# A change to a kernel

A Trainium2 kernel in raw Bass. Each change is traced through the code before it is run; then its result is given, and at the end why.

## The inputs

From the reference program:

~~~python
D_MODEL = 1024
BATCH = 1
SEQ = 256
DEPTH = 2
F32 = jnp.float32
EPS = 1e-6
MEM_LEN = 256
MAX_POS_OFFSET = 1024
SSM_WIDTH = 512
SSM_GROUP = 16
SSM_GROUPS = SSM_WIDTH // SSM_GROUP
SSM_STATE = 64
DT_MIN = 1e-3
DT_MAX = 1e-1
ATT_HEAD_DIM = 64
ATT_SLOTS = 4
DIL_PAIRS = ((128, 1), (512, 4), (2048, 16))
N_DIL = len(DIL_PAIRS)
ATT_HEADS = ATT_SLOTS * N_DIL
ATT_WIDTH = ATT_HEADS * ATT_HEAD_DIM
ATT_OUT = ATT_SLOTS * ATT_HEAD_DIM
BLOCK = 128
ROPE_THETA = 10000.0
X_HEADS = 4
X_HEAD_DIM = 128
X_WIDTH = X_HEADS * X_HEAD_DIM
N_BRANCH = 3
IN_COLS = SSM_WIDTH + 3 * ATT_WIDTH + X_WIDTH + N_BRANCH * D_MODEL
D_FF = 2816
N_EXPERTS = 8
TOP_K = 2
D_FF_EXPERT = 3584
N_DENSE = (DEPTH + 1) // 2
N_MOE = DEPTH // 2
kernel_name = 'hybrid_s5_dilated_memory_moe_block'
~~~

The reference program's inputs, by name, type and shape:

~~~text
x: float32 [1, 256, 1024]
mem: float32 [1, 256, 1024]
positions: int32 [1, 256]
norm_mix: float32 [2, 1024]
w_in: float32 [2, 1024, 6400]
ssm_a_re: float32 [2, 32, 64]
ssm_a_im: float32 [2, 32, 64]
ssm_log_dt: float32 [2, 32]
ssm_b_re: float32 [2, 32, 64, 16]
ssm_b_im: float32 [2, 32, 64, 16]
ssm_c_re: float32 [2, 32, 16, 64]
ssm_c_im: float32 [2, 32, 16, 64]
ssm_d: float32 [2, 512]
ssm_w_glu: float32 [2, 512, 1024]
w_ssm_out: float32 [2, 512, 1024]
att_q_norm: float32 [2, 64]
att_k_norm: float32 [2, 64]
w_att_out: float32 [2, 256, 1024]
norm_mem: float32 [2, 1024]
w_mem_kv: float32 [2, 1024, 1024]
mem_q_norm: float32 [2, 128]
mem_k_norm: float32 [2, 128]
w_mem_out: float32 [2, 512, 1024]
w_o: float32 [2, 1024, 1024]
norm_ffn: float32 [2, 1024]
ffn_w_gate: float32 [1, 1024, 2816]
ffn_w_up: float32 [1, 1024, 2816]
ffn_w_down: float32 [1, 2816, 1024]
moe_w_router: float32 [1, 1024, 8]
moe_w_gate: float32 [1, 8, 1024, 3584]
moe_w_up: float32 [1, 8, 1024, 3584]
moe_w_down: float32 [1, 8, 3584, 1024]
~~~

## The kernel

This version passes the check below. Parts that the changes do not touch are left out, as marked.

~~~python
import math
from contextlib import ExitStack
import numpy as np
import concourse.bass as bass
from concourse import mybir
F32 = mybir.dt.float32
F32R = mybir.dt.float32r
I32 = mybir.dt.int32
ALU = mybir.AluOpType
ACT = mybir.ActivationFunctionType
AX = mybir.AxisListType
P = 128
BANK = 512
# ... lines 14 to 21 left out
def decoder_trunk(nc, x_in, mem_in, positions, norm_mix, w_in, a_re, a_im, log_dt, b_re, b_im,
# ... lines 23 to 25 left out
    _, SEQ, D = x_in.shape
    MEM = mem_in.shape[1]
    L = norm_mix.shape[0]
    C = SEQ // P
    KD = D // P
    COLS = w_in.shape[2]
    GROUPS, STATE = a_re.shape[1:]
    GCH = b_re.shape[3]
    SSM = GROUPS * GCH
    KS = SSM // P
    NJ = GROUPS * STATE // P
    HD = g_q.shape[1]
# ... lines 38 to 41 left out
    HEADS = NG * SLOTS
    AW = HEADS * HD
    XD = g_mq.shape[1]
    XW = w_mem_kv.shape[2] // 2
    XH = XW // XD
    Q0, K0, V0, MQ0, GATE0 = SSM, SSM + AW, SSM + 2 * AW, SSM + 3 * AW, SSM + 3 * AW + XW
# ... lines 48 to 51 left out
    TILE = 2048
    KT = TILE // BANK
# ... lines 54 to 56 left out
    KV_TILES, IN_FULL = 4, COLS // BANK
# ... lines 58 to 66 left out
    def sem(name):
        if name not in sems:
            sems[name] = ctx.enter_context(nc.semaphore(name))
        return sems[name]
    def buffers(stack):
        return lambda name, shape, dt=F32: stack.enter_context(nc.sbuf_tensor(name, shape, dt))
    with ctx:
        sb = buffers(ctx)
        ps = ctx.enter_context(nc.psum_tensor("ps", [P, 8, BANK], F32))
# ... lines 76 to 81 left out
        hT = sb("hT", [P, KD, SEQ])
# ... lines 83 to 87 left out
        before = sb("before", [P, P])
# ... lines 89 to 98 left out
        dsk = sb("dsk", [P, L, KS])
# ... lines 100 to 107 left out
        uT = mb("uT", [P, KS, SEQ])
        gT = mb("gT", [P, KS, SEQ])
# ... lines 110 to 113 left out
        cT = mb("cT", [P, NJ, 2, 2 * GCH])
# ... lines 115 to 179 left out
        def flat(t):
            names = "abcd"[:len(t.shape) - 1]
            return t[:].rearrange(f"p {' '.join(names)} -> p ({' '.join(names)})")
# ... lines 183 to 192 left out
        soT = uT
        xT = "xT"
        oatt = z[:, :, Q0:Q0 + SLOTS * HD]
        oT = hT
        omem = z[:, :, MQ0:MQ0 + XW]
        omT = gT
        sig = z[:, :, K0:K0 + SSM]
        merged = h
        b_raw = z[:, 1, GATE0:GATE0 + 2 * NJ * GCH].rearrange("p (r j c) -> p r j c", r=2, j=NJ)
        b_bar = z[:, 1, GATE0 + 512:GATE0 + 512 + 2 * NJ * 2 * GCH].rearrange(
            "p (r j c) -> p r j c", r=2, j=NJ)
        b_tmp = z[:, 0, GATE0 + 1024:GATE0 + 1024 + NJ * GCH].rearrange("p (j c) -> p j c", j=NJ)
        b_tmp2 = z[:, 0, GATE0 + 1280:GATE0 + 1280 + NJ * GCH].rearrange("p (j c) -> p j c", j=NJ)
        sp16 = z[0:NJ, 0, GATE0 + 1536:GATE0 + 1536 + 12 * P].rearrange("j (i s) -> j i s", i=12)
        c_raw = z[:, 0, GATE0:GATE0 + 2 * 4 * P].rearrange("p (r q s) -> p r q s", r=2, q=4)
        def blocks(w, k0, k1, n0, n1):
            return w[k0 * P:k1 * P, n0:n1].rearrange("(k p) n -> p k n", p=P)
        def mix_tiles(l):
            t = [blocks(w_mem_kv[l], KT * i, KT * i + KT, BANK * n, BANK * n + BANK)
                 for n in range(2) for i in range(2)]
            t += [blocks(w_in[l], KT * i, KT * i + KT, BANK * n, BANK * n + BANK)
                  for n in range(IN_FULL) for i in range(2)]
            t += [blocks(w_in[l], 0, KD, IN_FULL * BANK, COLS)]
            t += [blocks(w_glu[l], 0, KT, BANK * n, BANK * n + BANK) for n in range(2)]
            t += [blocks(w_ssm_out[l], 0, KT, BANK * n, BANK * n + BANK) for n in range(2)]
            t += [blocks(w_att_out[l], 0, 2, 0, D)]
            t += [blocks(w_mem_out[l], 0, KT, BANK * n, BANK * n + BANK) for n in range(2)]
            t += [blocks(w_o[l], KT * i, KT * i + KT, BANK * n, BANK * n + BANK)
                  for n in range(2) for i in range(2)]
            assert len(t) == MIX_TILES
            return t
        full = [sem(f"tile_arrived_{r}") for r in range(R)]
        COL_TILES = 2 + IN_FULL + 1 + 2 + 1 + 3 * 2 + 2
        def tile_uses():
            uses, col, mid = [], 0, 0
            for count, per_column, others in ((KV_TILES, 2, 0), (2 * IN_FULL, 2, 0), (1, 1, 0), (2, 1, 0),
# ... lines 229 to 233 left out
                        uses.append(("middle_tiles_used", mid))
                    else:
                        col += 2 if per_column == 0.5 else 1
                        uses.append(("columns_done", col))
# ... lines 238 to 244 stand in the diff
            name, count = USES[i]
# ... lines 246 to 262 stand in the diff
            n = KD // 2 + l * sum(b for _, b in BATCHES)
            for key, b in BATCHES:
                n += b
                if key == name:
                    return n
        full_e = [sem(f"expert_tile_arrived_{r}") for r in range(RM)]
        params = sem("params_loaded")
        lparams = [sem(f"layer_params_loaded{l}") for l in range(L)]
# ... lines 271 to 275 left out
        def _(sp):
            def load(n, src, shift=0):
                if n >= R:
# ... lines 279 to 281 left out
                    else:
                        name, count = USES[i]
                        sp.wait_ge(sem(name), count + (0 if n < BASE[1] + R else {"columns_done": COL_TILES}.get(name, MIDDLE)))
# ... lines 285 to 291 left out
            for i, g in enumerate((norm_mix, norm_mem, norm_ffn)):
                for l in range(L):
                    if (i, l) != (1, 0):
                        sp.dma_start(gains[:, i, l, :], g[l].rearrange("(k p) -> p k", p=P)).then_inc(params, 16)
            for l in range(L):
                sp.dma_start(dsk[:, l, :], ssm_d[l].rearrange("(q p) -> p q", p=P)).then_inc(params, 16)
                sp.dma_start(gmq[:, l, 0:1], g_mq[l].rearrange("(p o) -> p o", o=1)).then_inc(params, 16)
                sp.dma_start(gmq[:, l, 1:2], g_mk[l].rearrange("(p o) -> p o", o=1)).then_inc(params, 16)
                sp.dma_start(gqk[:, l, 0, :], g_q[l:l + 1, :].to_broadcast([P, HD])).then_inc(params, 16)
                sp.dma_start(gqk[:, l, 1, :], g_k[l:l + 1, :].to_broadcast([P, HD])).then_inc(params, 16)
            sp.dma_start(pos_i[:], positions.rearrange("o (c p) -> p (o c)", p=P)).then_inc(sem("pos_loaded"), 16)
            for l in range(L):
# ... lines 304 to 323 left out
            sp.wait_ge(sem("slot_used"), L * (UNITS + 2))
            sp.wait_ge(sem("probsT_ready"), L * UNITS)
# ... lines 326 to 369 left out
        def _(pool):
            built = sem("pool_chain")
            n = [0]
            def chain(ins):
                n[0] += 1
                ins.then_inc(built, 1)
                pool.wait_ge(built, n[0])
# ... lines 377 to 399 left out
            for l in range(L):
# ... lines 401 to 408 left out
                rsqrt_mean(flat(rqk2), flat(rqk), HD, (sem("qk_squared"), l + 1), sem("qk_rs"))
                rsqrt_mean(flat(rm2), flat(rm), XD, (sem("mqk_squared"), l + 1), sem("mqk_rs"))
                rsqrt_mean(rs[:, 2:2 + C], ss[:, 2:2 + C], D, (sem("x_squared"), 2 * l + 2), sem("x_rs"))
        @block.tensor
        def _(pe):
# ... lines 414 to 434 left out
            acc = [0]
            split_tiles = [0]
            def part(n, i, tiles, lhs, k_tile, width=BANK):
                pair = 2 * (acc[0] % 2)
                if acc[0] >= 2 and i == 0:
                    pe.wait_ge(sem("columns_used"), acc[0] - 1)
                if lhs is xT:
                    m = split_tiles[0]
                    split_tiles[0] += 1
                    pe.wait_ge(sem("mixer_lo_ready"), m + 1)
                    w_hi = hi_m[:, m % 2, :].rearrange("p (k n) -> p k n", n=width)
                    w_lo = ring_lo[:, (n + i) % R, :].rearrange("p (k n) -> p k n", n=width)
                else:
                    w = tile(n + i, width)
                for c in range(C):
                    for k in range(k_tile):
                        kk = i * k_tile + k
                        o, t = ps[:, pair + c, 0:width], slice(c * P, (c + 1) * P)
                        first, end = kk == 0, kk == tiles * k_tile - 1
                        if lhs is xT:
                            last = split_product(o, xT_hi[:, kk, t], xT_lo[:, kk, t], w_hi[:, k, :], w_lo[:, k, :],
                                                 first, end)
                        else:
                            last = nc.tensor.matmul(o, lhs[:, kk, t], w[:, k, :], start=first, stop=end,
                                                    skip_group_check=True)
                if i < tiles - 1:
                    last.then_inc(sem("middle_tiles_used"), 1)
                else:
                    acc[0] += 1
                    last.then_inc(sem("columns_done"), 1)
            def columns(n, tiles, lhs, k_tile, width=BANK):
                for i in range(tiles):
                    part(n, i, tiles, lhs, k_tile, width)
            def mixer(l):
# ... lines 469 to 475 left out
                columns(n, 2, xT, KT)
                columns(n + 2, 2, xT, KT)
# ... lines 478 to 483 left out
                n_in = n
                columns(n, 2, hT, KT)
# ... lines 486 to 489 left out
                    batch([c_raw[:, r, q, :] for q in range(4)])
                pe.wait_ge(sem("columns_used"), acc[0])
                for q in range(0, KS, 2):
# ... lines 493 to 500 stand in the diff
                        j = 2 * v + i
                        o = 32 * (j % 4)
                        for r in range(2):
# ... lines 504 to 512 stand in the diff
                    for i in range(2):
# ... lines 514 to 523 stand in the diff
                    for i in range(0, HEADS // 2, 2):
                        o = Q0 + qk * AW + i * P
                        batch([z[:, c, o + d * P:o + (d + 1) * P] for d in range(2) for c in range(C)],
                              (sem("qk_ready"), l + 1))
# ... lines 528 to 570 left out
                for s in range(UNITS + 2):
                    if s >= 1:
                        pe.wait_ge(sem("slot_used"), (UNITS + 2) * l + s)
                    if 1 <= s <= UNITS:
                        pe.wait_ge(sem("probs_ready"), UNITS * l + s)
                    if s >= 2:
                        pe.wait_ge(sem("probsT_ready"), UNITS * l + s - 1)
                    if 1 <= s <= UNITS:
# ... lines 579 to 581 left out
                    if s < UNITS:
                        last = scores(s)
                    last.then_inc(sem("slot_done"), 1)
                    if s < len(FILL):
                        t, i = FILL[s]
                        if t == "glu":
                            if i == 0:
                                pe.wait_ge(sem("gelu_ready"), l + 1)
                            part(n_in + 2 * IN_FULL + 1 + i, 0, 1, gT, KS)
                        elif t == "transposes":
                            pe.wait_ge(sem("columns_used"), acc[0])
                            pair = 2 * (acc[0] % 2)
                            for q in range(KS):
                                for c in range(C):
                                    col = (q % 2 * C + c) * P
                                    last = nc.tensor.transpose(ps[:, pair + q // 2, col:col + P],
# ... lines 598 to 607 stand in the diff
                            part(n_in + 2 * t, 0, 1, xT, KD, 256)
                        else:
                            part(n_in + 2 * t, i, 2, xT, KT)
                n = n_in + 2 * IN_FULL + 5
                pe.wait_ge(sem("slot_used"), (UNITS + 2) * (l + 1))
# ... lines 613 to 618 stand in the diff
                        for t in range(2):
                            columns(n, 1, lhs, KS)
                            n += 1
                    else:
                        w = tile(n, D)
                        for half in range(2):
                            pair = 2 * (acc[0] % 2)
                            pe.wait_ge(sem("columns_used"), acc[0] - 1)
                            for c in range(C):
                                for k in range(2):
                                    last = nc.tensor.matmul(ps[:, pair + c, :], lhs[:, k, c * P:(c + 1) * P],
                                                            w[:, k, half * BANK:(half + 1) * BANK],
                                                            start=k == 0, stop=k == 1)
                            acc[0] += 1
# ... lines 633 to 638 left out
                columns(n, 2, xT, KT)
                columns(n + 2, 2, xT, KT)
# ... lines 641 to 647 left out
            def dense():
# ... lines 649 to 656 left out
                def act_transposes(f):
                    pe.wait_ge(sem("act_ready"), f)
                    for j in range(2):
                        for c in range(C):
                            last = nc.tensor.transpose(ps[:, 2, j * SEQ + c * P:j * SEQ + (c + 1) * P],
# ... lines 662 to 797 left out
        def _(act):
            emptied = [0]
            cols = [0]
# ... lines 801 to 824 left out
            def take_columns(dst):
                act.wait_ge(sem("columns_done"), cols[0] + 1)
                pair = 2 * (cols[0] % 2)
                last = nc.scalar.activation(dst, ps[:, pair:pair + 2, 0:dst.shape[2]], ACT.Copy)
                cols[0] += 1
                last.then_inc(sem("columns_used"), 1)
# ... lines 831 to 848 left out
            def mixer(l):
# ... lines 850 to 852 left out
                if l == 0:
# ... lines 854 to 870 left out
                    act.wait_ge(params, 16 * (3 * L - 1 + 5 * L))
# ... lines 872 to 879 left out
                nc.scalar.activation(sp16[:, 5, :], sp16[:, 9, :], ACT.Sin, scale=-1.0, bias=half_pi[0:NJ, :])
# ... lines 881 to 886 left out
                take_columns(kv[:, :, 0:BANK])
                take_columns(kv[:, :, BANK:2 * BANK])
                from_batch(lambda b: [(spT[:, 0:6, :], b[:, 0:6 * NJ].rearrange("p (i j) -> p i j", i=6), 1.0)])
                for q in range(0, KD, 2):
                    from_batch(pairs(hT, q, lambda k: gains[:, 0, l, k:k + 1]))
                take_columns(z[:, :, 0:BANK])
                for r in range(2):
                    from_batch(lambda b: [(bT[:, :, r, :], b.rearrange("p (q s) -> p q s", q=4), 1.0)])
                for r in range(2):
                    def moves(b):
                        v = b.rearrange("p (j g c) -> p j g c", g=2, c=GCH)
                        return [(cT[g * STATE:(g + 1) * STATE, :, r, g * GCH:(g + 1) * GCH],
# ... lines 899 to 902 left out
                for q in range(0, KS, 2):
                    from_batch(pairs(uT, q))
                act.wait_ge(sem("phase_ready"), l + 1)
                nc.scalar.activation(flat(sintab), flat(sintab), ACT.Sin, scale=TWO_PI)
                nc.scalar.activation(flat(costab), flat(costab), ACT.Sin, scale=-TWO_PI,
                                     bias=half_pi[:]).then_inc(sem("rotation_ready"), 1)
                take_columns(z[:, :, BANK:2 * BANK])
                def head_squares(src, o, dim, heads, sums, scrap):
                    act.wait_ge(sem("columns_used"), cols[0])
                    for c in range(C):
                        for hd in range(heads):
# ... lines 914 to 920 stand in the diff
                            last = head_squares(z, Q0 + i * AW, HD, HEADS,
                                                lambda c, hd: rqk[:, c, i * HEADS + hd:i * HEADS + hd + 1],
                                                lambda c, hd: hi_m[:, c, (i * HEADS + hd) * HD:(i * HEADS + hd + 1) * HD])
                            if i == 1:
                                last.then_inc(sem("qk_squared"), 1)
                    for i, (src, o) in enumerate(((z, MQ0), (kv, 0))):
                        if n == SQUARES_AT[2 + i]:
                            last = head_squares(src, o, XD, XH, lambda c, hd: rm[:, i, c, hd:hd + 1],
# ... lines 929 to 937 stand in the diff
                weights_high(l, 2)
                for qk in range(2):
                    for i in range(0, HEADS // 2, 2):
# ... lines 941 to 944 left out
                for s in range(UNITS + 2):
                    if 1 <= s <= UNITS:
                        w = (4 if s > ATT_UNITS else NG * ((s - 1) // SLOTS + 1)) * P
                        act.wait_ge(sem("slot_done"), (UNITS + 2) * l + s + 1)
                        nc.scalar.activation(pT[:, 0:w], flat_banks(6, 2)[:, 0:w], ACT.Copy).then_inc(
                            sem("probsT_ready"), 1)
                    if s < ATT_UNITS:
                        w = NG * (s // SLOTS + 1) * P
                        act.wait_ge(sem("max_ready"), UNITS * l + s + 1)
# ... lines 954 to 956 left out
                    elif s < UNITS:
                        c, hd = (s - ATT_UNITS) // 2, (s - ATT_UNITS) % 2 * 2
                        act.wait_ge(sem("max_ready"), UNITS * l + s + 1)
# ... lines 960 to 967 left out
                    if s < len(FILL):
                        t, i = FILL[s]
                        if t == "glu" and i == 1:
                            act.wait_ge(sem("columns_done"), cols[0] + 2)
                            pair = 2 * ((cols[0] + 1) % 2)
                            nc.scalar.activation(sig, ps[:, pair:pair + 2, :], ACT.Sigmoid).then_inc(
                                sem("glu_gate_ready"), 1)
                            act.wait_ge(sem("columns_used"), cols[0])
                            for c in range(C):
                                last = nc.scalar.activation(z[:, c, GATE0:GATE0 + D], z[:, c, GATE0:GATE0 + D],
                                                            ACT.Sigmoid)
                            last.then_inc(sem("ssm_gate_ready"), 1)
                            cols[0] += 2
                        elif t == "transposes":
                            act.wait_ge(sem("columns_done"), cols[0] + 1)
                            pair = 2 * (cols[0] % 2)
# ... lines 984 to 991 stand in the diff
                            take_columns(z[:, :, t * BANK:(t + 1) * BANK])
                for c in range(C):
                    last = nc.scalar.activation(z[:, c, GATE0 + D:COLS], z[:, c, GATE0 + D:COLS], ACT.Sigmoid)
                last.then_inc(sem("gates_ready"), 1)
# ... lines 996 to 1002 stand in the diff
                    b = ps[:, 4 + emptied[0] % 4, :]
                    nc.scalar.activation(xT_hi[:, q:q + 2, :], b.rearrange("p (k t) -> p k t", k=2),
                                         ACT.Copy).then_inc(sem("xT_hi_ready"), 1)
                    emptied[0] += 1
                weights_high(l, 2)
                cols[0] += 2
                act.wait_ge(sem("columns_used"), COL_TILES * (l + 1))
# ... lines 1010 to 1017 left out
            def dense():
# ... lines 1019 to 1024 left out
                for q in range(0, KD, 2):
                    def moves(b):
                        return [(hT_hi[:, q + i, :], b[:, i * SEQ:(i + 1) * SEQ], gains[:, 2, 0, q + i:q + i + 1])
# ... lines 1028 to 1066 left out
            def experts():
                def split(c, M, s, turn):
                    hi_part(ring_e[:, c % RM, :], (full_e[c % RM], 16 * (turn + 1)), M, s)
                act.wait_ge(sem("h_ready"), 2 * L + 1)
# ... lines 1071 to 1137 left out
        def _(dve):
            done = sem("vector_chain")
            n = [0]
            V = nc.vector
            def chain(ins):
                n[0] += 1
                ins.then_inc(done, 1)
                dve.wait_ge(done, n[0])
# ... lines 1146 to 1154 left out
            def weights_low(l, count=1):
                for _ in range(count):
# ... lines 1157 to 1160 left out
                    V.tensor_tensor(ring_lo[:, n % R, :], ring[:, n % R, :], hi_m[:, m % 2, :].bitcast(F32),
                                    ALU.subtract).then_inc(sem("mixer_lo_ready"), 1)
            operands = [0]
            def operand_low(batch):
                for q in range(0, KD, 2):
# ... lines 1166 to 1168 left out
                    V.tensor_tensor(xT_lo[:, q:q + 2, :], b.rearrange("p (k t) -> p k t", k=2),
                                    xT_hi[:, q:q + 2, :].bitcast(F32), ALU.subtract).then_inc(
# ... lines 1171 to 1206 left out
            def ssm_setup(l):
# ... lines 1208 to 1232 left out
                chain(V.tensor_tensor(s[:, 3, :], s[:, 3, :], s[:, 7, :], ALU.subtract))
                V.tensor_tensor(s[:, 0, :], s[:, 0, :], s[:, 0, :], ALU.mult)
                chain(V.tensor_tensor(s[:, 1, :], s[:, 1, :], s[:, 1, :], ALU.mult))
                chain(V.tensor_tensor(s[:, 0, :], s[:, 0, :], s[:, 1, :], ALU.add))
# ... lines 1237 to 1244 left out
                V.memset(cT[:], 0.0).then_inc(sem("cT_zero"), 1)
                dve.wait_ge(sem("transposed_used"), batches_to(l, "ssm"))
                f_re, f_im = spread(spT[:, 4, :], 2, GCH), spread(spT[:, 5, :], 2, GCH)
                for r, (p, q, op) in enumerate(((f_re, f_im, ALU.subtract), (f_im, f_re, ALU.add))):
# ... lines 1249 to 1258 left out
                for j in range(NJ):
                    last = V.tensor_scalar(costab[:, j, :], ramp[:], spT[:, 2, j:j + 1], ROUND, ALU.mult, ALU.add)
                chain(last)
                chain(V.tensor_scalar(flat(costab), flat(costab), ROUND, None, ALU.subtract))
                for j in range(NJ):
                    last = V.scalar_tensor_tensor(out=sintab[:, j, :], in0=ramp[:], scalar=spT[:, 3, j:j + 1],
                                                  in1=costab[:, j, :], op0=ALU.mult, op1=ALU.subtract)
                V.tensor_tensor(spT[:, 6, :], spT[:, 2, :], spT[:, 3, :], ALU.subtract)
                chain(last)
                chain(V.memset(stat[:, 0, 3:4], 0.0))
                for j in range(NJ):
                    last = V.scalar_tensor_tensor(out=sintab[:, j, :], in0=ramp[:], scalar=spT[:, 6, j:j + 1],
                                                  in1=sintab[:, j, :], op0=ALU.mult, op1=ALU.add)
                chain(last)
                chain(V.tensor_scalar(flat(sintab), flat(sintab), 0.4999999, -0.4999999, ALU.min, ALU.max))
                V.scalar_tensor_tensor(out=flat(costab), in0=flat(sintab), scalar=-1.0, in1=flat(sintab),
                                       op0=ALU.mult, op1=ALU.max).then_inc(sem("phase_ready"), 1)
            def ssm(l):
                dve.wait_ge(sem("rotation_ready"), l + 1)
                for v in range(NJ // 2):
# ... lines 1279 to 1311 stand in the diff
                for qk in range(2):
                    for r in range(2):
                        for half in range(2):
                            g = gqk[:, l, qk, half * 32:(half + 1) * 32]
# ... lines 1316 to 1322 stand in the diff
                mk = kv[:, :, 0:XW]
                for t, r in ((t1, 0), (t2, 1)):
                    for i in range(2):
                        for c in range(C):
                            w = slice(i * AW, (i + 1) * AW)
                            last = V.tensor_tensor(t[:, c, w].rearrange("p (h d) -> p h d", d=HD),
                                                   qk[:, c, w].rearrange("p (h d) -> p h d", d=HD),
                                                   spread(rgain[:, i, r, c, :], 1, HEADS), ALU.mult)
                chain(last)
# ... lines 1332 to 1337 stand in the diff
                V.tensor_tensor(by_head, by_head, spread(rqk2[:], 3, HD), ALU.mult).then_inc(sem("qk_ready"), 1)
                dve.wait_ge(sem("mqk_rs"), l + 1)
                for i, t in enumerate((mq, mk)):
# ... lines 1341 to 1345 left out
                V.tensor_tensor(xT_lo[:], hT[:], xT_hi[:].bitcast(F32), ALU.subtract).then_inc(
                    sem("input_lo_ready"), 1)
                weights_low(l)
            def attention(l):
# ... lines 1350 to 1362 left out
                for s in range(UNITS + 2):
                    dve.wait_ge(sem("slot_done"), (UNITS + 2) * l + s + 1)
                    if s >= 2:
                        last = take(s - 2)
                    if s < ATT_UNITS:
                        c = s // SLOTS
                        w = NG * (c + 1) * P
                        if s >= 2:
                            dve.wait_ge(sem("probs_ready"), UNITS * l + s - 1)
                        last = V.scalar_tensor_tensor(
                            out=sc[:, s % 2, 0:w], in0=ps[:, 4:6, :].rearrange("p b n -> p (b n)")[:, 0:w],
                            scalar=-HD ** -0.5, in1=mask[:, c * NG * P:c * NG * P + w], op0=ALU.mult, op1=ALU.subtract)
                        last.then_inc(sem("slot_used"), 1)
                        dve.wait_ge(sem("slot_used"), (UNITS + 2) * l + s + 1)
                        V.tensor_reduce(stat[:, s, 0:1], sc[:, s % 2, 0:w], AX.X, ALU.min).then_inc(sem("max_ready"), 1)
                    elif s < UNITS:
# ... lines 1379 to 1382 left out
                        dve.wait_ge(sem("slot_used"), (UNITS + 2) * l + s + 1)
# ... lines 1384 to 1387 left out
                    if s <= AHEAD:
                        weights_low(l)
                    if s == GLU_AT:
# ... lines 1391 to 1400 stand in the diff
                last = V.tensor_tensor(sout, ps[:, pair:pair + 2, :], sig, ALU.mult)
                last.then_inc(sem("columns_used"), 2)
                cols[0] += 2
            cols = [0]
            CT = 2 + IN_FULL + 1
            def gated(b, half, l):
                dve.wait_ge(sem("columns_done"), cols[0] + 1)
                pair = 2 * (cols[0] % 2)
                o = slice(half * BANK, (half + 1) * BANK)
                g = z[:, :, GATE0 + b * D + half * BANK:GATE0 + b * D + (half + 1) * BANK]
                if b == 0:
                    V.tensor_tensor(merged[:, :, o], ps[:, pair:pair + 2, :], g, ALU.mult).then_inc(
                        sem("columns_used"), 1)
                else:
                    V.tensor_tensor(g, ps[:, pair:pair + 2, :], g, ALU.mult).then_inc(sem("columns_used"), 1)
                dve.wait_ge(sem("columns_used"), cols[0] + 1)
                cols[0] += 1
                if b > 0:
                    last = V.tensor_tensor(merged[:, :, o], merged[:, :, o], g, ALU.add)
                    if b == 2 and half == 1:
                        last.then_inc(sem("merged_ready"), 1)
# ... lines 1422 to 1427 stand in the diff
                        weights_low(l)
                    for half in range(2):
                        gated(b, half, l)
                operand_low(batches_to(l, "mem_out"))
                weights_low(l, 3)
                for half in range(2):
                    dve.wait_ge(sem("columns_done"), cols[0] + 1)
                    pair = 2 * (cols[0] % 2)
                    o = slice(half * BANK, (half + 1) * BANK)
                    last = V.tensor_tensor(x[:, :, o], ps[:, pair:pair + 2, :], x[:, :, o], ALU.add)
                    last.then_inc(sem("columns_used"), 1)
                    cols[0] += 1
                dve.wait_ge(sem("x_rs"), 2 * l + 2)
                scale_rows(h, x, 2).then_inc(sem("h_ready"), 1)
            def lo_part(src, m, shift):
                dve.wait_ge(sem("hi_ready"), m + 1 + shift)
                last = V.tensor_tensor(lo[:, m % H, :], src, hi[:, m % H, :].bitcast(F32), ALU.subtract)
                last.then_inc(sem("lo_ready"), 1)
            def act_low(a):
                dve.wait_ge(sem("aT_hi_ready"), a)
                V.tensor_tensor(aT_lo[:], ps[:, 2, :], aT_hi[:].bitcast(F32), ALU.subtract).then_inc(
# ... lines 1449 to 1453 left out
            def dense():
# ... lines 1455 to 1458 left out
                for q in range(0, KD, 2):
                    dve.wait_ge(sem("hT_hi_ready"), q // 2 + 1)
                    for i in range(2):
                        b = ps[:, 4 + (batches_to(0, "merged") + q // 2) % 4, i * SEQ:(i + 1) * SEQ]
                        last = V.scalar_tensor_tensor(out=hT_lo[:, q + i, :], in0=b, scalar=gains[:, 2, 0, q + i:q + i + 1],
                                                      in1=hT_hi[:, q + i, :].bitcast(F32), op0=ALU.mult,
                                                      op1=ALU.subtract)
# ... lines 1466 to 1489 left out
            def route():
# ... lines 1491 to 1512 left out
                V.tensor_tensor(lg[:], lg[:], spread(rstat[:, 0:2], 2, NE), ALU.subtract).then_inc(
# ... lines 1514 to 1528 left out
            def experts():
# ... lines 1530 to 1539 left out
                def gathered_low(count):
                    dve.wait_ge(sem("xe_hi_ready"), count)
                    V.tensor_tensor(xe_lo[:], xe[:], xe_hi[:].bitcast(F32), ALU.subtract).then_inc(
# ... lines 1543 to 1545 left out
                def add_rows(e_here, e):
                    dve.wait_ge(sem("added"), 4 * e + 1)
                    for c in range(C):
                        for half in range(2):
# ... lines 1550 to 1552 left out
                            V.scalar_tensor_tensor(x[:, c, o], ps[:, ADD_BANKS[i], :],
                                                   gate[:, c, bass.ds(e_here, 1)], x[:, c, o], ALU.mult,
                                                   ALU.add).then_inc(sem("added"), 1)
                def expert(e_here, e, gathers, first_one, last_one):
# ... lines 1557 to 1591 left out
                    V.tensor_tensor(y_lo[:], ps[:, 4:6, :].rearrange("p b n -> p (b n)"), y_hi[:].bitcast(F32),
                                    ALU.subtract).then_inc(sem("y_ready"), 1)
# ... lines 1594 to 1611 left out
                with dve.If(busiest > P):
                    V.tensor_scalar(slot_of[:], slot_of[:], float(P), None, ALU.subtract).then_inc(sem("slots_moved"), 1)
# ... lines 1614 to 1648 left out
~~~

## The check

Each version is built for the chip and then run in the instruction-level simulator with its race detector on. The run must end, and the outputs must be finite and agree with the reference within bounds. A version can fail by a data race, a semaphore race, a deadlock, NaN or inf, wrong values, a read of memory that it has not written, or a refusal by the build. The simulator fills memory that was never written with NaN and refuses most reads of bytes that still belong to an earlier tile.

## Change 1, to the kernel above

~~~diff
--- before.py
+++ after.py
@@ -238,7 +238,7 @@
             assert col == COL_TILES and len(uses) == MIX_TILES
             return uses, mid
         USES, MIDDLE = tile_uses()
-        SSM_COLS_ = 2 + sum((2, 1) * (NJ // 4)) // 2
+        SSM_COLS_ = 2 + NJ // 2 // 2
         SPLIT = [*range(KV_TILES), *range(KV_TILES + 2 * (SSM_COLS_ + 1) + 1, KV_TILES + 2 * IN_FULL + 1),
                  *range(MIX_TILES - 4, MIX_TILES)]
         def mixer_use(l, i):
@@ -246,17 +246,16 @@
             return sem(name), count + l * {"columns_done": COL_TILES}.get(name, MIDDLE)
         ATT_UNITS = C * SLOTS
         UNITS = ATT_UNITS + C * XH // 2
-        VISIT_PARTS = (2, 1) * (NJ // 4)
-        SSM_COLS = 2 + sum(VISIT_PARTS) // 2
-        wa, wb, wv, wp = [z[:, i // 2, SSM_COLS * BANK + i % 2 * 4 * SEQ:SSM_COLS * BANK + (i % 2 + 1) * 4 * SEQ]
-                          .rearrange("p (i r t) -> p i r t", i=2, r=2) for i in range(4)]
+        SSM_COLS = SSM_COLS_
+        wa, wb, wp, *wv = [z[:, i // 3, SSM_COLS * BANK + i % 3 * 4 * SEQ:SSM_COLS * BANK + (i % 3 + 1) * 4 * SEQ]
+                           .rearrange("p (i r t) -> p i r t", i=2, r=2) for i in range(5)]
         SQUARES_AT = (3, 4, 6, 5)
         assert Q0 + AW <= 4 * BANK and Q0 + 2 * AW <= 5 * BANK and MQ0 + XW <= 7 * BANK
         FILL = [(t, i) for t in range(SSM_COLS + 1, IN_FULL) for i in range(2)][1:] + [(IN_FULL, 0), ("glu", 0), ("glu", 1)]
         AHEAD = len(FILL) - 2 - 2
         GLU_AT = len(FILL)
-        FILL += [("none", 0), ("transposes", 0), ("branch", 0), ("branch", 1)]
-        assert (SSM_COLS - 1) * BANK >= GATE0 and len(FILL) <= UNITS
+        FILL += [("none", 0), ("transposes", 0)]
+        assert (SSM_COLS + 1) * BANK >= GATE0 and len(FILL) == UNITS + 2
         BATCHES = (("ssm", 1), ("h", KD // 2), ("b", 2), ("c", 2), ("u", KS // 2), ("qk", HEADS // 2), ("mem_qk", XH),
                    ("att_out", 1), ("mem_out", XH // 2), ("merged", KD // 2), ("ffn", KD // 2))
         def batches_to(l, name):
@@ -493,8 +492,7 @@
                     batch([z[:, c, (q + i) * P:(q + i + 1) * P] for i in range(2) for c in range(C)])
                 columns(n + 2, 2, hT, KT)
                 pe.wait_ge(sem("transposed_used"), tr[0])
-                parts = [(t, i) for t in range(2, SSM_COLS) for i in range(2)]
-                for v in range(NJ // 2):
+                def rotated_input(v):
                     if v > 0:
                         pe.wait_ge(sem("bu_used"), NJ // 2 * l + v)
                     for i in range(2):
@@ -504,9 +502,7 @@
                             last = nc.tensor.matmul(ps[:, 4 + i, r * SEQ:(r + 1) * SEQ], bT[o:o + 32, j // 4, r, :],
                                                     uT[o:o + 32, j // 4, :], start=True, stop=True)
                     last.then_inc(sem("bu_done"), 1)
-                    for _ in range(VISIT_PARTS[v]):
-                        t, i = parts.pop(0)
-                        part(n_in + 2 * t, i, 2, hT, KT)
+                def state_output(v):
                     pe.wait_ge(sem("states_ready"), NJ // 2 * l + v + 1)
                     if v >= 4 and v % 2 == 0:
                         pe.wait_ge(sem("y_used"), KS * l + v // 2 - 1)
@@ -514,10 +510,16 @@
                         j = 2 * v + i
                         o = 32 * (j % 4)
                         for r in range(2):
-                            last = nc.tensor.matmul(ps[o:o + 32, 6, (j // 4 % 2) * SEQ:(j // 4 % 2 + 1) * SEQ],
-                                                    cT[:, j, r, :], wv[:, i, r, :], start=r == 0, stop=r == 1,
+                            last = nc.tensor.matmul(ps[o:o + 32, 6 + j // 4 % 2, 0:SEQ],
+                                                    cT[:, j, r, :], wv[v % 2][:, i, r, :], start=r == 0, stop=r == 1,
                                                     skip_group_check=True)
                     last.then_inc(sem("y_done"), 1)
+                rotated_input(0)
+                for v in range(NJ // 2):
+                    if v + 1 < NJ // 2:
+                        rotated_input(v + 1)
+                    part(n_in + 2 * (2 + v // 2), v % 2, 2, hT, KT)
+                    state_output(v)
                 columns(n_in + 2 * SSM_COLS, 2, hT, KT)
                 part(n_in + 2 * (SSM_COLS + 1), 0, 2, hT, KT)
                 for qk in range(2):
@@ -598,10 +600,6 @@
                                                                sout[:, c, q * P:(q + 1) * P], ident[:])
                             acc[0] += 1
                             last.then_inc(sem("columns_done"), 1)
-                        elif t == "branch":
-                            if i == 0:
-                                pe.wait_ge(sem("columns_used"), acc[0])
-                            part(n_in + 2 * IN_FULL + 3 + i, 0, 1, soT, KS)
                         elif t == "none":
                             pass
                         elif t == IN_FULL:
@@ -613,6 +611,9 @@
                 batch([oatt[:, c, i * P:(i + 1) * P] for i in range(2) for c in range(C)])
                 for q in range(0, XH, 2):
                     batch([omem[:, c, (q + i) * P:(q + i + 1) * P] for i in range(2) for c in range(C)])
+                pe.wait_ge(sem("columns_used"), acc[0])
+                for i in range(2):
+                    part(n_in + 2 * IN_FULL + 3 + i, 0, 1, soT, KS)
                 pe.wait_ge(sem("transposed_used"), tr[0])
                 for lhs, tiles in ((oT, 1), (omT, 2)):
                     if tiles == 2:
@@ -914,7 +915,10 @@
                             last = nc.scalar.activation(scrap(c, hd), src[:, c, o + hd * dim:o + (hd + 1) * dim],
                                                         ACT.Square, accum_out=sums(c, hd))
                     return last
-                for n in range(2, SSM_COLS):
+                for n in range(2, SSM_COLS + 1):
+                    if n == SSM_COLS:
+                        act.wait_ge(sem("y_used"), KS * (l + 1))
+                        nc.scalar.activation(flat(gT), flat(gT), ACT.Gelu_apprx_tanh).then_inc(sem("gelu_ready"), 1)
                     take_columns(z[:, :, n * BANK:(n + 1) * BANK])
                     for i in range(2):
                         if n == SQUARES_AT[i]:
@@ -929,9 +933,6 @@
                                                 lambda c, hd: xT_hi[:, XH * i + hd, c * XD:(c + 1) * XD])
                             if i == 0:
                                 last.then_inc(sem("mqk_squared"), 1)
-                act.wait_ge(sem("y_used"), KS * (l + 1))
-                nc.scalar.activation(flat(gT), flat(gT), ACT.Gelu_apprx_tanh).then_inc(sem("gelu_ready"), 1)
-                take_columns(z[:, :, SSM_COLS * BANK:(SSM_COLS + 1) * BANK])
                 act.wait_ge(sem("qk_squared"), l + 1)
                 act.wait_ge(sem("mqk_squared"), l + 1)
                 nc.scalar.activation(flat(xT_hi), flat(hT), ACT.Copy).then_inc(sem("input_hi_ready"), 1)
@@ -984,8 +985,6 @@
                             nc.scalar.activation(flat(soT), flat_banks(pair, 2), ACT.Copy).then_inc(
                                 sem("columns_used"), 1)
                             cols[0] += 1
-                        elif t == "branch":
-                            cols[0] += 1
                         elif t == IN_FULL:
                             take_columns(z[:, :, IN_FULL * BANK:COLS])
                         elif t not in ("glu", "none") and i == 1:
@@ -996,7 +995,7 @@
                 from_batch(pairs(oT, 0))
                 for q in range(0, XH, 2):
                     from_batch(pairs(omT, q))
-                cols[0] += 4
+                cols[0] += 6
                 weights_high(l, 2)
                 for q in range(0, KD, 2):
                     act.wait_ge(sem("transposed"), emptied[0] + 1)
@@ -1279,33 +1278,39 @@
                     j = 2 * v
                     cos, sin = costab[:, j:j + 2, :], sintab[:, j:j + 2, :]
                     bu = ps[:, 4:6, :].rearrange("p j (r t) -> p j r t", r=2)
+                    if v > 0:
+                        dve.wait_ge(sem("states_ready"), NJ // 2 * l + v)
                     dve.wait_ge(sem("bu_done"), NJ // 2 * l + v + 1)
                     V.tensor_tensor(wa[:], bu, spread(cos, 2, 2), ALU.mult)
                     V.tensor_tensor(wb[:, :, 0, :], bu[:, :, 1, :], sin, ALU.mult)
                     last = V.tensor_tensor(wb[:, :, 1, :], bu[:, :, 0, :], sin, ALU.mult)
                     last.then_inc(sem("bu_used"), 1)
                     dve.wait_ge(sem("bu_used"), NJ // 2 * l + v + 1)
-                    V.tensor_tensor(wv[:, :, 0, :], wa[:, :, 0, :], wb[:, :, 0, :], ALU.add)
-                    chain(V.tensor_tensor(wv[:, :, 1, :], wa[:, :, 1, :], wb[:, :, 1, :], ALU.subtract))
+                    w = wv[v % 2]
+                    if v >= 2:
+                        dve.wait_ge(sem("y_done"), NJ // 2 * l + v - 1)
+                    V.tensor_tensor(w[:, :, 0, :], wa[:, :, 0, :], wb[:, :, 0, :], ALU.add)
+                    chain(V.tensor_tensor(w[:, :, 1, :], wa[:, :, 1, :], wb[:, :, 1, :], ALU.subtract))
                     for i in range(2):
                         for r in range(2):
                             last = V.tensor_tensor_scan(wp[:, i, r, :], spT[:, 0, j + i:j + i + 1].to_broadcast([P, SEQ]),
-                                                        wv[:, i, r, :], 0.0, ALU.mult, ALU.add)
+                                                        w[:, i, r, :], 0.0, ALU.mult, ALU.add)
                     chain(last)
                     V.tensor_tensor(wa[:], wp[:], spread(cos, 2, 2), ALU.mult)
                     chain(V.tensor_tensor(wb[:], wp[:], spread(sin, 2, 2), ALU.mult))
-                    V.tensor_tensor(wv[:, :, 0, :], wa[:, :, 0, :], wb[:, :, 1, :], ALU.subtract)
-                    V.tensor_tensor(wv[:, :, 1, :], wa[:, :, 1, :], wb[:, :, 0, :], ALU.add).then_inc(
+                    V.tensor_tensor(w[:, :, 0, :], wa[:, :, 0, :], wb[:, :, 1, :], ALU.subtract)
+                    V.tensor_tensor(w[:, :, 1, :], wa[:, :, 1, :], wb[:, :, 0, :], ALU.add).then_inc(
                         sem("states_ready"), 1)
-                    if v % 2 == 1:
-                        q = v // 2
-                        dve.wait_ge(sem("y_done"), NJ // 2 * l + v + 1)
-                        if q == 0:
-                            dve.wait_ge(params, 16 * (3 * L - 1 + 5 * L))
-                        last = V.scalar_tensor_tensor(out=gT[:, q, :], in0=uT[:, q, :], scalar=dsk[:, l, q:q + 1],
-                                                      in1=ps[:, 6, q % 2 * SEQ:(q % 2 + 1) * SEQ], op0=ALU.mult,
-                                                      op1=ALU.add)
-                        last.then_inc(sem("y_used"), 1)
+                    if v >= 2 and v % 2 == 0:
+                        skip_path(l, v // 2 - 1)
+                skip_path(l, KS - 1)
+            def skip_path(l, q):
+                dve.wait_ge(sem("y_done"), NJ // 2 * l + 2 * q + 2)
+                if q == 0:
+                    dve.wait_ge(params, 16 * (3 * L - 1 + 5 * L))
+                V.scalar_tensor_tensor(out=gT[:, q, :], in0=uT[:, q, :], scalar=dsk[:, l, q:q + 1],
+                                       in1=ps[:, 6 + q % 2, 0:SEQ], op0=ALU.mult,
+                                       op1=ALU.add).then_inc(sem("y_used"), 1)
             def attention_inputs(l):
                 if l == 0:
                     dve.wait_ge(sem("rope_ready"), 1)
@@ -1316,7 +1321,7 @@
                             last = V.tensor_tensor(rgain[:, qk, r, :, half * 32:(half + 1) * 32], rope[:, r],
                                                    spread(g, 1, C), ALU.mult)
                 chain(last)
-                dve.wait_ge(sem("columns_used"), COL_TILES * l + 2 + SSM_COLS - 1)
+                dve.wait_ge(sem("columns_used"), COL_TILES * l + 2 + (Q0 + 2 * AW) // BANK)
                 qk = z[:, :, Q0:Q0 + 2 * AW]
                 by_head = qk.rearrange("p c (h d) -> p c h d", d=HD)
                 mq = z[:, :, MQ0:MQ0 + XW]
@@ -1332,6 +1337,7 @@
                 a = t1[:].rearrange("p c (h d) -> p c h d", d=HD)
                 b = t2[:].rearrange("p c (h d) -> p c h d", d=HD)
                 lo_, hi_ = slice(0, HD // 2), slice(HD // 2, HD)
+                dve.wait_ge(sem("qk_squared"), l + 1)
                 V.tensor_tensor(by_head[:, :, :, lo_], a[:, :, :, lo_], b[:, :, :, hi_], ALU.subtract)
                 chain(V.tensor_tensor(by_head[:, :, :, hi_], b[:, :, :, lo_], a[:, :, :, hi_], ALU.add))
                 dve.wait_ge(sem("qk_rs"), l + 1)
@@ -1391,10 +1397,6 @@
                         glu(l)
                     elif s >= 1 and s <= len(FILL) and FILL[s - 1][0] == "transposes":
                         cols[0] += 1
-                    elif s >= 1 and s <= len(FILL) and FILL[s - 1][0] == "branch":
-                        if FILL[s - 1][1] == 0:
-                            dve.wait_ge(sem("ssm_gate_ready"), l + 1)
-                        gated(0, FILL[s - 1][1], l)
             def glu(l):
                 dve.wait_ge(sem("glu_gate_ready"), l + 1)
                 pair = 2 * (cols[0] % 2)
@@ -1422,6 +1424,10 @@
                     else:
                         chain(last)
             def merge(l):
+                cols[0] += 1
+                dve.wait_ge(sem("ssm_gate_ready"), l + 1)
+                for half in range(2):
+                    gated(0, half, l)
                 dve.wait_ge(sem("gates_ready"), l + 1)
                 for b in range(1, 3):
                     if b == 2:
~~~

### Trace

1. The diff in order.
 - Constants: `SSM_COLS_`/`SSM_COLS`; scratch `wa, wb, wp, *wv` in `z`, with `wv` now a pair; the `assert`s; `FILL` loses "branch".
 - PE: `rotated_input(v)`, `state_output(v)`, one `part` per visit; y goes to banks 6 and 7, columns 0:SEQ.
 - PE: the branch parts move behind the mem_out batches.
 - ACT: gelu moves into the column loop at `n == SSM_COLS`; branch counts fold into `cols[0] += 6`.
 - DVE: `ssm` gets double-buffered `w`, waits on `states_ready` and `y_done`, and a delayed `skip_path`.
 - DVE: `attention_inputs` waits for fewer columns and adds `qk_squared`; `gated(0, ...)` moves to `merge`.

2. Numbers. AW = 768, COLS = 512+2304+512+3072 = 6400, IN_FULL = 12, NJ = 32*64/128 = 16 (8 visits), KS = 4, Q0 = 512, MQ0 = 2816, GATE0 = 3328, UNITS = 8+4 = 12. `SSM_COLS` = 2+8//2 = 6 (was 8). `FILL` is t = 7..11 twice less one = 9, plus 3 = 12, so GLU_AT = 12 and AHEAD = 8; plus 2 = 14 = UNITS+2, so the assert holds. (6+1)*512 = 3584 >= 3328 holds.

3. Does the scratch fit, and does a column land on live scratch? Base 3072, `i % 3 * 1024`: row c=0 holds wa 3072, wb 4096, wp 5120..6144; row c=1 holds wv0 3072 and wv1 4096..5120. All lie below 6400. Columns taken during the visits are 2..5, ending at 3072. Column 6 (3072:3584) is taken only after `act.wait_ge(sem("y_used"), KS * (l + 1))`. The fourth `y_used` comes from the last `skip_path`, itself after `y_done` 8, so PE and DVE have finished with the scratch.

4. Does scratch overwrite staging that is still read? c_raw is z[:,0,3328:4352], b_bar is z[:,1,3840:4864], sp16 is z[0:16,0,4864:6400]. The b and c transposes precede the u batches in PE order. The first wa write waits `bu_done` 1, issued after `pe.wait_ge(sem("transposed_used"), tr[0])`. Matmuls complete in program order (the Trainium skill's TensorE page), so those reads are over.

5. PE/DVE interleave. PE issues rot0; rot1, part, state0; rot2, part, state1; and so on. rot1 waits `bu_used` 1, given by DVE visit 0 from rot0. state0 waits `states_ready` 1. rot2 waits `bu_used` 2: DVE visit 1 needs its own `states_ready` 1 and `bu_done` 2, both available. DVE visit 2 needs `bu_done` 3 and `y_done` 1 (state0, before rot2). Its `skip_path(l, 0)` needs `y_done` 2, from state1, which needs only `states_ready` 2. At v=7: `y_done` 6 is state5, issued before rot7. After the loop, `skip_path(l, 3)` needs `y_done` 8. No cycle.

6. Is `wv[v % 2]` rewritten while PE reads it? Visit v >= 2 waits `NJ // 2 * l + v - 1`: at v=2, value 1, so visit 0's matmuls are done; at v=7, value 6, so visit 5's are. Closed. wa/wb reuse: `dve.wait_ge(sem("states_ready"), NJ // 2 * l + v)` puts the previous readers behind. wp's readers are chained before the next scan.

7. Bank conflicts. Banks 4 and 5 are rewritten by rot(v) only after visit v-1's `bu_used`. Bank 6 takes v = 0,1,4,5 and bank 7 takes v = 2,3,6,7. v=4 waits `y_used` 1 (q=0, bank 6 read); v=6 waits `y_used` 2 (q=1, bank 7). While DVE reads bank 6 for q=0, PE writes bank 7 at most. Different banks run clean by the Trainium skill's PSUM page. The later qk batches into banks 4..7 wait `qk_ready`, issued by DVE after the last `skip_path`. Closed.

8. Row tiles: rotated_input uses rows o..o+31, i=0 into bank 4 and i=1 into bank 5. Successive visits into one bank are separated by `bu_used`. Closed.

9. Columns. Visit parts use t = 2+v//2, i = v%2: columns 2..5, two halves each. Column 6 and half of 7 follow, then `FILL[0]` = (7,1). ACT takes 2..6 in its loop, and part(7,0) needs `columns_used` only through column 5, so ACT holding column 6 for `y_used` blocks nothing that DVE needs.

10. Split-tile counts. `SPLIT` middle = range(19, 29): 10 tiles, (7,1) through (12,0). DVE `weights_low`: 1 in `attention_inputs`, plus s = 0..8 gives 9: total 10. ACT has `weights_high(l, 2)` plus calls in left-out lines; a per-slot count tied to AHEAD = 8 would give 10. Those lines cannot be checked.

11. Squares against the rotation. DVE waits `columns_used` 2+4 = 6, so columns 0..3 (to 2048) are in z, covering Q and K. ACT squares q at n=3 and k at n=4; the in-place writes to `by_head` now follow `dve.wait_ge(sem("qk_squared"), l + 1)`, incremented by the k squares. mq squares run at n=6, after column 6; the mq multiply waits `mqk_rs`, behind `mqk_squared`. Does the earlier write of t1/t2 hit a buffer ACT still uses? Their declarations are left out; the printed scrap buffers are hi_m and xT_hi, and nothing printed shows an alias.

12. Attention tail. PE's glu parts are at s = 10, 11; ACT's `glu_gate_ready` at s=11; DVE `glu` at s=12; PE transposes at s=13 wait `columns_used` for all. ACT copies to soT at s=13. DVE's "transposes" branch would need s=14, beyond range(14); `merge` replaces it with `cols[0] += 1`. ACT's `cols[0] += 6` covers branch 2 plus the former 4. Counts agree.

13. The moved branch parts. After the batches PE waits `columns_used` at acc, including ACT's soT copy, then uses tiles n_in+27 and +28, in ring order before n = n_in+29. `gated(0)` waits `ssm_gate_ready`, which ACT gives at s=11. Gate columns 6..8 were taken at n=6 and in `FILL` slots before that. The ACT batch copies to oT/omT need only PE batches, so PE reaches the parts. gT is overwritten as omT after the glu parts completed, which ACT itself awaited.

14. Weighing: no printed line yields a failure. The riskiest new access is the double-buffered `wv` with ACT's column 6 over it, closed by `y_done` at `v - 1` and by the `y_used` wait before that column. Remaining doubt is on the left-out t1/t2 placement and the left-out `weights_high` schedule. The forecast is a pass.

Verdict before the run: it passes the check (chance of passing: 81 in 100).

### Result

The version passed the check. It also gave the right result on a Trainium2 chip.

## Why change 1 passed

A near version failed with a data race:

~~~text
RaceCondition: Single-core race (core 0)
WRITE(z) without proper synchronization with prior op READ(z) which is Activation instruction #86, but this WRITE is only synchronized with Activation instructions through #85.
Prior Instruction I-5100 : ACT Activation wait:S[columns_used]>=7 out=[dt.float32r@hi_m_set+768:[[4096, 128], [1, 64]], dt.float32@rqk_set+12:[[48, 128], [1, 1]]] in=[dt.float32@z_set+1280:[[12800, 128], [1, 64]], 0, 1, 0] func=ActivationFunctionType.Square 
[cut]
~~~

From that version to this one:

~~~diff
--- before.py
+++ after.py
@@ -1322,5 +1322,5 @@
                                                    spread(g, 1, C), ALU.mult)
                 chain(last)
-                dve.wait_ge(sem("columns_used"), COL_TILES * l + 2 + SSM_COLS - 1)
+                dve.wait_ge(sem("columns_used"), COL_TILES * l + 2 + (Q0 + 2 * AW) // BANK)
                 qk = z[:, :, Q0:Q0 + 2 * AW]
                 by_head = qk.rearrange("p c (h d) -> p c h d", d=HD)
@@ -1338,4 +1338,5 @@
                 b = t2[:].rearrange("p c (h d) -> p c h d", d=HD)
                 lo_, hi_ = slice(0, HD // 2), slice(HD // 2, HD)
+                dve.wait_ge(sem("qk_squared"), l + 1)
                 V.tensor_tensor(by_head[:, :, :, lo_], a[:, :, :, lo_], b[:, :, :, hi_], ALU.subtract)
                 chain(V.tensor_tensor(by_head[:, :, :, hi_], b[:, :, :, lo_], a[:, :, :, hi_], ALU.add))
~~~

The likeliest break is the in-place rotation of q and k in `z`. ACT still reads the unrotated values there for `head_squares`, and DVE overwrites them through `by_head`.

The near version waited for `COL_TILES * l + 2 + SSM_COLS - 1`, which is 7 when `SSM_COLS` is 6 and l = 0. The seventh increment is the take of column 4. ACT issues the k squares only after that take, at n = 4. The message fits: the read waits for `columns_used` >= 7, starts at z+1280 = Q0 + AW, and its sum goes to rqk+12, so it is k head 0 in row block 0. The write was ordered only through ACT instruction #85, likely the take of column 4, while the read is #86. The writing instruction is cut off; it is likely the first `by_head` subtract.

In the earlier kernel `SSM_COLS` was 8, so the same expression gave 9, the take of column 6, which ACT issues after the k squares. The count covered them incidentally.

This version waits only for 6, enough to read columns 0 to 3, and puts `dve.wait_ge(sem("qk_squared"), l + 1)` before the first write. The last k square increments that semaphore, and the ScalarE queue is strict FIFO by the Trainium skill's TensorE page, so the q squares are behind it too. The rule, ordering a write after an earlier read, comes from the message.

The trace in hindsight. Step 11 decided it: it placed the squares at n = 3 and n = 4 and closed the in-place writes with `qk_squared`, the line the near version lacks. Step 14 nevertheless named `wv` as the riskiest access.

Step 7 is false in "PE writes bank 7 at most": while DVE runs `skip_path(l, 0)`, PE may also write banks 4 and 5 through `rotated_input(3)` and a column pair in banks 0 to 3 through `part`. None of these is bank 6, so its conclusion holds. The other counts recompute.

Step 10 rested on the left-out `weights_high` calls and step 11 on the left-out `t1`/`t2` declarations. The pass settles both for this run in the simulator, and the chip's right result agrees.

To carry over. When a change alters how many column takes precede an in-place rewrite, recompute what a count-based wait such as `columns_used` still covers, and check that every earlier reader on another engine is behind a wait that covers it.
